# A change to a kernel

A Trainium2 kernel in raw Bass. Each change is traced through the code before it is run; then its result is given, and at the end why.

## The inputs

From the reference program:

~~~python
D_MODEL = 1024
BATCH = 1
SEQ = 1024
DEPTH = 1
DEC_BATCH = 8
DEC_SEQ = 4
PAST_LEN = 8192
PAGE_SIZE = 128
DN_HEADS = 8
DN_HEAD_DIM = 64
DN_WIDTH = DN_HEADS * DN_HEAD_DIM
QKV_DIM = 3 * DN_WIDTH
CONV_W = 4
DN_CHUNK = 64
S5_GROUP_CH = 16
S5_WIDTH = D_MODEL // 2
S5_GROUPS = S5_WIDTH // S5_GROUP_CH
S5_STATE = 64
IN_COLS = QKV_DIM + DN_WIDTH + 2 * DN_HEADS + S5_WIDTH + 2 * D_MODEL
MOE_GROUPS = 4
EXPERTS_PER_GROUP = 8
N_EXPERTS = MOE_GROUPS * EXPERTS_PER_GROUP
TOP_K = 2
EXPERT_FF = 256
RMS_EPS = 1e-6
L2_EPS = 1e-6
kernel_name = 'hybrid_gdn_s5_hmoe_step'
~~~

The reference program's inputs, by name, type and shape:

~~~text
x_prompt: float32 [1, 1024, 1024]
x_sample: float32 [8, 4, 1024]
state_conv: float32 [1, 8, 3, 1536]
state_delta: float32 [1, 8, 8, 64, 64]
state_ssm_re: float32 [1, 8, 32, 64]
state_ssm_im: float32 [1, 8, 32, 64]
norm_mix_w: float32 [1, 1024]
w_in: float32 [1, 1024, 4624]
conv_w: float32 [1, 4, 1536]
a_log: float32 [1, 8]
dt_bias: float32 [1, 8]
head_norm_w: float32 [1, 64]
w_a_up: float32 [1, 512, 1024]
s5_lambda_re: float32 [1, 32, 64]
s5_lambda_im: float32 [1, 32, 64]
s5_log_step: float32 [1, 32]
s5_b_re: float32 [1, 32, 64, 16]
s5_b_im: float32 [1, 32, 64, 16]
s5_c_re: float32 [1, 32, 16, 64]
s5_c_im: float32 [1, 32, 16, 64]
s5_d: float32 [1, 512]
w_glu: float32 [1, 512, 512]
w_b_up: float32 [1, 512, 1024]
w_o: float32 [1, 1024, 1024]
norm_ffn_w: float32 [1, 1024]
w_router_coarse: float32 [1, 1024, 4]
w_router_fine: float32 [1, 1024, 32]
w_expert_up: float32 [1, 32, 1024, 512]
w_expert_down: float32 [1, 32, 256, 1024]
norm_final_w: float32 [1024]
~~~

## The kernel

This version passes the check below. Parts that the changes do not touch are left out, as marked.

~~~python
from contextlib import ExitStack
import concourse.bass as bass
from concourse import mybir
F32 = mybir.dt.float32
I32 = mybir.dt.int32
ALU = mybir.AluOpType
ACT = mybir.ActivationFunctionType
AX = mybir.AxisListType.X
D = 1024
SEQ = 1024
NB, TS = 8, 4
NS = NB * TS
NT = SEQ + NS
KD = D // 128
TT_ = (NT + 127) // 128
# ... lines 16 to 26 left out
L = 8
K5 = SEQ // L
KS = K5 + NB
NG, EG = 4, 8
E = NG * EG
FF = 256
EPS = 1e-6
NTILE = (2 * NT + E * 127) // 128
# ... lines 35 to 50 left out
def hybrid_step(nc, x_p, x_s, st_conv, st_delta, st_re, st_im, norm_mix, w_in, conv_w, a_log, dt_bias, head_norm,
# ... lines 52 to 55 left out
    with ctx:
# ... lines 57 to 74 left out
        h2_d = dram("h2_d", (NT, D))
        x_d = dram("x_d", (E * 128, D))
        idx_d = dram("idx_d", (NTILE * 128, 1))
        y_d = dram("y_d", (NTILE * 128, D))
# ... lines 79 to 89 left out
        arena = sb("arena", [128, ARENA])
        def at(off, *dims):
            n = 1
            for d in dims:
                n *= d
            v = arena[:, off:off + n]
            if len(dims) == 2:
                return v.rearrange("p (a b) -> p a b", a=dims[0])
            if len(dims) == 3:
                return v.rearrange("p (a b c) -> p a b c", a=dims[0], b=dims[1])
            return v
# ... lines 101 to 106 left out
        R = STG + 2 * L * KS
        xt = [at(R + i * D, D) for i in range(TT_)]
        xsq = at(R + TT_ * D, D)
        scale_of = [at(R + (TT_ + 1) * D + 128 * i, 128) for i in range(2)]
# ... lines 111 to 175 left out
        r += HP * NT
        KN, VN = at(r, HP, NC_, C), at(r + 4096, HP, NC_, C)
        r += 8192
        NA = at(r, C, C)
        PRo = r + 4096
        PR = at(PRo, 2048)
        gc_row = at(ARENA - 1124, SEQ)
        TP = at(r + 6144, C, C)
        S2 = [at(r + 6144 + i * 512, HP, 128) for i in range(2)]
        TB_ORDER = (3, 0, 1, 2)
        NAb = at(r, 2 * (HC * C + HC)).rearrange("p (s x) -> p s x", s=2)
        TPb = at(r + 6144, 2 * (HC * C + HC)).rearrange("p (s x) -> p s x", s=2)
        TB = [at(o, NC_, 128) for o in (r, r + 2048, r + 4096, R + 6400)]
        Td = [at(o, 8, 128) for o in (r + 14336, r + 6144)]
        NAz = [at(r + 7168 + i * 1024, 8, 128) for i in range(2)]
        QTm = [at(r + 9216 + i * 512, 512) for i in range(2)]
        r += 10240
        KQ = at(r, HP, NC_, C)
        G0, G1, chunk_on = at(r, NT), at(r + NT, NT), at(r + 2 * NT, SEQ)
        r += 4096
        assert r <= ARENA, (r, ARENA)
        W_O = at(0, KD, D)
        WAU = at(WR, 4, D)
        MIX = at(R, KD, NT)
        q = R + 8448 + HP * NT
        WBU = at(q, 4, D)
        x1 = at(q, TT_, D)
        GT = [[at(q + 9216 + (2 * i + j) * NT, NT) for j in range(2)] for i in range(2)]
        ZT = [at(q + 9216 + 4 * NT, NT), at(q + 9216 + 5 * NT, NT)]
        SQ2, RN2 = [at(R + i * NT, NT) for i in range(2)], [at(R + (2 + i) * NT, NT) for i in range(2)]
        OSN = at(ARENA - 1124, HP, 128)
        Y2 = at(q + 8192 + 10240, 4, NT)
        assert q + 18432 + 4 * NT <= ARENA
        NWE = 3
        WU = [at(i * 6144, KD, 2 * FF) for i in range(NWE)]
        WD = [at(i * 6144 + 4096, 2, D) for i in range(NWE)]
        q2 = NWE * 6144
        xg = [at(q2 + i * D, D) for i in range(2)]
        xgT = [at(q2 + 2048 + i * D, KD, 128) for i in range(2)]
        yo = [at(q2 + 4096 + i * D, D) for i in range(2)]
        gact = [at(q2 + 6144 + i * FF, FF) for i in range(2)]
        hact = [at(q2 + 6656 + i * FF, FF) for i in range(2)]
        hactT = [at(q2 + 7168 + i * 256, 2, 128) for i in range(2)]
        assert q2 + 7680 <= q
        JF = at(2 * TT_ * D, D)
        q += 9216
        h2T = [at(q + i * D, KD, 128) for i in range(2)]
        WRr = at(q + 2048, KD, 36)
# ... lines 224 to 232 stand in the diff
        q += D
        off = [q]
        def small(*dims):
            n = 1
            for d in dims:
                n *= d
            off[0] += n
            return at(off[0] - n, *dims)
        lg, lf = small(TT_, NG), small(TT_, NG, EG)
        m4, p4, ohg, sc4 = small(TT_), small(TT_), small(TT_, NG), small(TT_, NG)
        fs, fm, oh8, sc8 = small(TT_, EG), small(TT_, EG), [small(TT_, EG) for _ in range(2)], small(TT_, EG)
        m8, w12, e2 = [small(TT_) for _ in range(2)], [small(TT_) for _ in range(2)], small(TT_)
        E12 = [small(TT_, NG, EG) for _ in range(2)]
        Mt, Pfx, slot, sc32 = small(TT_, E), small(TT_, E), small(TT_, E), small(TT_, E)
        tot, tiles, incl, before, cnt, e_slot = [small(E) for _ in range(6)]
        zero = sb("zero", [128, 128])
        te_i = sb("te_i", [1, NTILE + 1], I32)
        NOV = NTILE - E
        SKIP = 8192.0
        pos, y_pos = small(2, TT_), small(TT_)
# ... lines 253 to 258 stand in the diff
        N1 = sb("N1", [128, 4, HP, NC_])
        gcP = sb("gcP", [128, 2, C])
        dlB = sb("dlB", [128, HP, NC_])
        abp = sb("abp", [H, 4])
        VS = sb("VS", [128, 3, TS, NB])
        CV = sb("CV", [128, 2, 3 + 3 * NB])
        st = sb("st", [128, 8])
        P = ctx.enter_context(nc.psum_tensor("P", [128, 8, 512], F32))
        s_const = sem("s_const")
        s_par = sem("s_par")
        s_par2 = sem("s_par2")
        s_xsq = sem("s_xsq")
        s_xs = sem("s_xs")
        s_w = [sem(f"s_wr{i}") for i in range(NWR)]
        s_job = sem("s_job")
        s_jev = sem("s_jev")
        s_6 = sem("s_6")
        s_6f = sem("s_6f")
        s_7 = sem("s_7")
        s_7f = sem("s_7f")
        s_dve = sem("s_dve")
        s_act = sem("s_act")
        s_stg = [sem("s_stg0"), sem("s_stg1")]
        s_ud = sem("s_ud")
        s_U = sem("s_U")
        s_disc = sem("s_disc")
        s_disca = sem("s_disca")
        s_P7 = sem("s_P7")
        s_Wp = sem("s_Wp")
        s_HB = sem("s_HB")
        s_y5 = sem("s_y5")
        s_ygd = sem("s_ygd")
        s_ygT = sem("s_ygT")
        s_gl = sem("s_gl")
        s_y2 = [sem("s_y2a"), sem("s_y2b")]
        s_fin = sem("s_fin")
        s_ctz = sem("s_ctz")
        s_CT = sem("s_CT")
        s_gla = sem("s_gla")
        s_glu = sem("s_glu")
        s_gluo = sem("s_gluo")
        s_out = sem("s_out")
        s_free = sem("s_free")
        s_abp = sem("s_abp")
        s_ab = sem("s_ab")
        s_ab2 = sem("s_ab2")
        s_gcd = sem("s_gcd")
        s_pairm = sem("s_pairm")
        s_pair = sem("s_pair")
# ... lines 308 to 340 left out
        s_rf = sem("s_rf")
        s_sm = sem("s_sm")
        s_o2 = sem("s_o2")
        s_os = sem("s_os")
        s_wau = sem("s_wau")
        s_wbu = sem("s_wbu")
        s_gt = [sem("s_gt0"), sem("s_gt1")]
        s_ya = sem("s_ya")
        s_yf = sem("s_yf")
        s_mix = sem("s_mix")
        s_wo = sem("s_wo")
        s_xr = [sem("s_xr0"), sem("s_xr1")]
        s_x = [sem(f"s_xt{i}") for i in range(3)] + s_z + s_gt + s_xr
        s_wb = sem("s_wb")
        s_wt = sem("s_wt")
        s_x1 = sem("s_x1")
        s_sq3 = sem("s_sq3")
        s_h2 = sem("s_h2")
        s_h2d = [sem("s_h2d0"), sem("s_h2d1")]
        s_h2s = [s_ygd, s_U]
        H2S = [16 * L * 4, 16 * L]
        s_io = sem("s_io")
        s_ex = sem("s_ex")
        s_exa = sem("s_exa")
        s_M = sem("s_M")
        s_pos = sem("s_pos")
        s_zid = sem("s_zid")
        s_sct = sem("s_sct")
        s_idn = sem("s_idn")
        s_idx = sem("s_idx")
        s_te = sem("s_te")
        s_yz = sem("s_yz")
        s_wd = [sem(f"s_wd{i}") for i in range(NWE)]
        s_xg = [sem("s_xg0"), sem("s_xg1")]
        s_up = sem("s_up")
        s_ga = sem("s_ga")
        s_ha = sem("s_ha")
        s_dn = sem("s_dn")
        s_yoa = sem("s_yoa")
        s_yov = sem("s_yov")
        s_yod = [sem("s_yod0"), sem("s_yod1")]
        s_yg = [sem(f"s_yg{i}") for i in range(3)]
        s_acc = sem("s_acc")
        s_sqf = sem("s_sqf")
        s_yout = sem("s_yout")
        s_yst = [sem("s_yst0"), sem("s_yst1")]
        s_wf = sem("s_wf")
        s_out4 = s_yst + [s_wo, s_wf]
        STORED = (0, 0, 16, 16)
# ... lines 390 to 395 stand in the diff
        s_qsd = [sem("s_qsd0"), sem("s_qsd1")]
        s_inv = sem("s_inv")
        s_na = sem("s_na")
        s_naz = [sem("s_naz0"), sem("s_naz1")]
        s_db = sem("s_db")
        s_dr = sem("s_dr")
        s_kzz = sem("s_kzz")
        s_vs = sem("s_vs")
        s_px = sem("s_px")
        s_cvo = [sem("s_cvo0"), sem("s_cvo1")]
        N7_X = 3 + 4 + L + 6
        N7_Y = GA // 2
        N_CONST = 16
        COL_Z, COL_AB = QKV, QKV + DN
        COL_U = COL_AB + 2 * H
        COL_G = COL_U + SW
        JOBS = [("u", j) for j in range(4)] + [("z", j) for j in range(4)] + [("g", j) for j in range(8)]
        N_JOBS_S5 = len(JOBS)
        J_W, J_Y = 5, 12
        AB = len(JOBS)
        JOBS += [("ab", 0)] + [(kind, 0) for kind in "qkv"] + [(kind, hp) for hp in range(1, HP) for kind in "qk"]
        JOBS += [("v", hp) for hp in range(1, HP)]
        N_JOBS_QKV = len(JOBS)
        JOBS += [("g", 8 + j) for j in range(8)]
        N_JOBS = len(JOBS)
        QSTEPS = range(AB, N_JOBS_QKV + 2)
        def job_col(kind, j):
            return {"u": COL_U, "z": COL_Z, "g": COL_G, "q": 0, "k": DN, "v": 2 * DN}[kind] + 128 * j
        def w_count(n):
            return 16 * (n // NWR + 1 + (n >= AB and n % NWR == AB % NWR))
        def up_count(i):
            return w_count(max(n for n in range(N_JOBS) if n % NWR == i % NWE)) + 16 * (i // NWE + 1)
        def post1(m):
            return JOBS[m] if AB < m < N_JOBS_QKV else None
        def f_tile(m):
            kind, hp = JOBS[m]
            return {"q": 0, "k": HP, "v": 2 * HP}[kind] + hp
# ... lines 433 to 438 stand in the diff
            return P[:, 2 * (p // 2):2 * (p // 2) + 2, :]
        w_view = w_in[0].rearrange("(k p) n -> p k n", p=128)
        def QK_COUNT(m):
            return sum(kind != "v" for kind, _ in JOBS[AB + 1:m + 1])
        def KZ_COUNT(m):
            return sum(kind != "q" for kind, _ in JOBS[AB + 1:m + 1])
        n7_scan = N7_X + N7_Y + 1 + 12 + sum({"q": 1 + 1, "k": 1 + 2 + 2 + 1, "v": 1 + 2 + 1}[k] for k, _ in
                                       JOBS[AB + 1:N_JOBS_QKV]) + 2 * HP
        def N7_R(i):
            return n7_scan + NC_ + i + 1
        def expert_tiles(eng, run):
            run(0, E)
            eng.wait_ge(s_te, 1)
            count = eng.value_load(te_i[0:1, NTILE:NTILE + 1], min_val=0, max_val=NTILE)
            for lo in range(E, NTILE, TGROUP):
                with eng.If(count > lo):
                    run(lo, lo + TGROUP)
        X_PARTS, Z_PARTS = 4, 8
        EARLY = NWE
        sent = {}
        block = ctx.enter_context(nc.Block())
        @block.gpsimd
        def _(pool):
            link = Count(pool, s_const)
            link(pool.memset(shift_id[:], 0.0))
            link(pool.affine_select(out=shift_id[:], in_=shift_id[:], compare_op=ALU.not_equal, fill=1.0, base=0,
                                    pattern=[[-1, 128 + (L - 1) * GC]], channel_multiplier=1))
            link(pool.memset(cst[:, 0:1], EPS))
            link(pool.memset(cst[:, 1:2], PI / 2))
            link(pool.memset(cst[:, 2:3], 1.0))
            link(pool.memset(head_ones[:], 0.0))
            link(pool.memset(head_ones[0:64, 0:64], 1.0))
            link(pool.memset(head_ones[64:128, 64:128], 1.0))
            link(pool.memset(head_sel[:], 0.0))
            link(pool.affine_select(out=head_sel[:], in_=head_sel[:], compare_op=ALU.not_equal, fill=1.0, base=0,
                                    pattern=[[-2, HP], [-1, 2], [0, 64]], channel_multiplier=1))
            link(pool.memset(later[:], 1.0))
            link(pool.affine_select(out=later[:], in_=later[:], compare_op=ALU.is_ge, fill=0.0, base=-1,
                                    pattern=[[1, 128]], channel_multiplier=-1))
            link(pool.memset(ones[:], 1.0))
            link(pool.memset(zero[:], 0.0))
            pool.sem_inc(s_yz, 1)
            for b in range(2):
                link(pool.memset(stage[b].rearrange("p (s k) -> p s k", s=L)[:, 0:L - TS, K5:KS], 0.0))
            pl = Count(pool, s_pool)
            pool.wait_ge(s_HB, 1)
            for d in range(2):
                pl(pool.memset(Hz[d], 0.0))
# ... lines 487 to 519 left out
                    pl(pool.memset(ring[b], 0.0))
            pool.sem_inc(s_rings, 1)
            for c in range(NC_):
                for ring, src, q, used in ((KB, KN, 1, s_wT), (VB, VN, 0, s_vu), (KDr, KN, 2, s_ou)):
                    if c >= 2:
                        pool.wait_ge(used, c - 1)
                    for b in range(2):
                        h = slice(64 * b, 64 * b + 64)
                        ins = pool.tensor_tensor(ring[c % 2][h, :, h], src[h, :, c, :],
                                                 N1[h, q, :, c].unsqueeze(2).broadcast_to([64, HP, 64]), ALU.mult)
                        if b == 0:
                            pl(ins)
                    ins.then_inc(s_kb, 1)
                    pool.wait_ge(s_kb, 3 * c + 1 + (KB, VB, KDr).index(ring))
            pool.wait_ge(s_mix, 1)
            pl(pool.iota(tok_i[:], pattern=[[128, TT_]], base=0, channel_multiplier=1))
            pl(pool.iota(des_i[:], pattern=[[1, NTILE]], base=0, channel_multiplier=0))
            pl(pool.memset(idx_n[:], 0.0))
            pool.sem_inc(s_io, 1)
            pool.wait_ge(s_yz, 1 + 16 * (X_PARTS + Z_PARTS))
            for i in range(TT_):
                n = rows(i)
                pool.wait_ge(s_h2, i + 1)
                pool.wait_ge(s_pos, i + 1)
                for j in range(2):
                    pool.indirect_dma_start(x_d, bass.IndirectOffsetOnAxis(pos_i[0:n, j, i:i + 1], 0), h2[i % 2][0:n, :],
                                            None, bounds_check=E * 128 - 1, oob_is_err=False).then_inc(s_h2d[i % 2], 16)
            for b in range(2):
                pool.wait_ge(s_h2d[b], 32 * ((TT_ + 1 - b) // 2))
            def further_rows():
                pool.wait_ge(s_zid, 16)
                for b in range(2):
                    pool.wait_ge(s_h2s[b], H2S[b] + 16 * ((TT_ + 1 - b) // 2))
                for i in range(TT_):
                    n = rows(i)
                    for j in range(2):
                        pool.indirect_dma_start(idx_d, bass.IndirectOffsetOnAxis(ypos_i[0:n, j, i:i + 1], 0),
                                                tokf[0:n, i:i + 1], None).then_inc(s_sct, 16)
                pool.wait_ge(s_idx, 1)
            def run(lo, hi):
                if lo == E:
                    further_rows()
                for i in range(lo, hi):
                    if i >= 2:
                        pool.wait_ge(s_xgT7, i - 1)
                        pool.wait_ge(s_xgT6, i - 1)
                    if i < E:
                        pool.dma_start(xg[i % 2], x_d[128 * i:128 * i + 128, :]).then_inc(s_xg[i % 2], 16)
# ... lines 568 to 576 stand in the diff
                    pool.wait_ge(s_job, N_JOBS + (p - GDEPTH) // 2 + 1)
# ... lines 578 to 586 stand in the diff
            def bank6():
                if n6[0]:
                    pe.wait_ge(s_6f, n6[0])
                n6[0] += 1
                return P[:, 6, :]
            def bank7():
                if n7[0]:
                    pe.wait_ge(s_7f, n7[0])
                n7[0] += 1
                return P[:, 7, :]
            def job(n, between=None):
                pe.wait_ge(s_w[n % NWR], w_count(n))
                if n >= 2:
                    pe.wait_ge(s_jev, n - 1)
                if post1(n - 2) and JOBS[n - 2][0] != "v":
                    pe.wait_ge(s_ssr, QK_COUNT(n - 2))
                b = NBK * (n % 2)
                w = wring[n % NWR]
                p = 64 if JOBS[n][0] == "ab" else 128
                for k in range(KD):
                    f, l = k == 0, k == KD - 1
                    for j in range(NBK):
                        m = pe.matmul(P[0:p, b + j, 0:TBK], w[:, k, 0:p], hT[:, k, TBK * j:TBK * j + TBK], start=f, stop=l)
                    if l:
                        m.then_inc(s_job, 1)
                    if between:
                        between(k)
            pe.wait_ge(s_const, 2)
            pe.wait_ge(s_par, 16 * 5)
            pe.transpose(bank6()[:, 0:65], PARN[0:65, :], ident[0:65, 0:65]).then_inc(s_6, 1)
            def first_job(j, k0):
                if (j, k0) == (0, 0):
                    pe.wait_ge(s_w[0], w_count(0))
                for k in range(k0, k0 + 4):
                    m = pe.matmul(P[:, j, 0:TBK], wring[0][:, k, :], hT[:, k, TBK * j:TBK * j + TBK], start=k == 0,
                                  stop=k == KD - 1)
                if (j, k0) == (NBK - 1, 4):
                    m.then_inc(s_job, 1)
            for i in range(TT_):
                n = rows(i)
                b = 6 - 2 * (i % 2)
                pe.wait_ge(s_xs, i + 1)
                pe.wait_ge(s_6f, max(i, 1))
                for k in range(KD):
                    m = pe.matmul(P[:, b + k // 4, 128 * (k % 4):128 * (k % 4) + n], xt[i][0:n, 128 * k:128 * k + 128],
                                  scale_of[i % 2][0:n, 0:n], start=True, stop=True)
                m.then_inc(s_6, 1)
                if i in (4, 5):
# ... lines 635 to 751 left out
            def samples(m):
                pe.wait_ge(s_vs, m - AB)
                pe.transpose(bank7()[0:NS, 0:128], VS[:, "qkv".index(JOBS[m][0])].rearrange("p t n -> p (t n)"),
# ... lines 755 to 930 left out
            def router(i):
# ... lines 932 to 934 left out
                for k in range(KD):
                    m = pe.matmul(bank[0:n, 0:NG + E], h2T[i % 2][:, k, 0:n], WRr[:, k, :], start=k == 0, stop=k == KD - 1)
                m.then_inc(s_6, 1)
            def places(i):
                pe.wait_ge(s_M, i + 1)
                bank = bank6()
                m = pe.matmul(bank[:, 0:E], later[:], Mt[:, i, :], start=True, stop=i == 0)
                if i > 0:
                    m = pe.matmul(bank[:, 0:E], ones[:], Pfx[:, i, :], start=False, stop=True)
                if i == TT_ - 1:
                    m = pe.matmul(bank[:, E:2 * E], ones[:], tot, start=True, stop=True)
# ... lines 946 to 972 left out
                                         ident)
                    m.then_inc(s_b, 1)
            def down(i):
                pe.wait_ge(s_hat, i + 1)
                pe.wait_ge(s_wd[i % NWE], 16 * (i // NWE + 1))
                if i >= 2:
                    pe.wait_ge(s_yoa, i - 1)
                    pe.wait_ge(s_yov, i - 1)
                b = 2 + 2 * (i % 2)
                for o in range(2):
                    for k in range(2):
                        m = pe.matmul(P[:, b + o, :], hactT[i % 2][:, k, :], WD[i % NWE][:, k, 512 * o:512 * o + 512],
                                      start=k == 0, stop=k == 1)
                m.then_inc(s_dn, 1)
            def run(lo, hi):
                if lo == E:
                    pe.wait_ge(s_idn, 16)
                    pe.transpose(bank6()[:, 0:NTILE], idx_n[:], ident[0:NTILE, 0:NTILE]).then_inc(s_6, 1)
                gathered(lo)
                for i in range(lo, hi):
                    pe.wait_ge(s_w[i % NWE], up_count(i))
                    pe.wait_ge(s_xgT6, i + 1)
                    pe.wait_ge(s_xgT7, i + 1)
                    if i >= 2:
                        pe.wait_ge(s_ha, i - 1)
                    for k in range(KD):
                        m = pe.matmul(P[:, i % 2, :], xgT[i % 2][:, k, :], WU[i % NWE][:, k, :], start=k == 0,
                                      stop=k == KD - 1)
                    m.then_inc(s_up, 1)
                    if i + 1 < hi:
                        gathered(i + 1)
                    if i > lo:
                        down(i - 1)
                    pe.wait_ge(s_ha, i + 1)
                    bank = bank6()
                    for k in range(2):
                        m = pe.transpose(bank[:, 128 * k:128 * k + 128], hact[i % 2][:, 128 * k:128 * k + 128], ident)
                    m.then_inc(s_6, 1)
                down(hi - 1)
                pe.wait_ge(s_yoa, hi)
                pe.wait_ge(s_yov, hi)
            expert_tiles(pe, run)
            pe.wait_ge(s_mix, 2)
            for p, i in enumerate(ORDER):
                if not summed_by_pe(p):
                    continue
                for o in range(2):
                    pe.matmul(bank_sum(p)[:, o, :], ident, x1[:, i, 512 * o:512 * o + 512], start=True, stop=False)
# ... lines 1021 to 1027 stand in the diff
        def _(dve):
            link = Count(dve, s_dve)
            n6 = [0]
            def bank6():
                n6[0] += 1
                dve.wait_ge(s_6, n6[0])
                return P[:, 6, :]
            def read6(ins):
                ins.then_inc(s_6f, 1)
                dve.wait_ge(s_6f, n6[0])
            for d in range(2):
                link(dve.memset(CTp[d], 0.0))
            dve.sem_inc(s_ctz, 1)
            read6(dve.tensor_copy(par[:], bank6()[:, 0:65]))
            def h_tile(i):
                n = rows(i)
                b = 6 - 2 * (i % 2)
                v = P[:, b:b + 2, :].rearrange("p a (k t) -> p (a k) t", k=4)[:, :, 0:n]
                dve.wait_ge(s_6, 2 + i)
                dve.tensor_tensor(hT[:, :, 128 * i:128 * i + n], v,
                                  par[:, W_MIX:W_MIX + KD].unsqueeze(2).broadcast_to([128, KD, n]),
                                  ALU.mult).then_inc(s_6f, 1)
                dve.wait_ge(s_6f, 2 + i)
            dve.wait_ge(s_const, 2)
            for i in range(TT_):
                n = rows(i)
                a = 4 * (i % 2)
                dve.wait_ge(s_xsq, 2 * (i + 1))
                link(dve.reciprocal(st[0:n, a + 3:a + 4], st[0:n, a + 2:a + 3]))
                dve.tensor_scalar(scale_of[i % 2][0:n, 0:n], ident[0:n, 0:n], st[0:n, a + 3:a + 4], None,
                                  ALU.mult).then_inc(s_xs, 1)
                dve.wait_ge(s_xs, i + 1)
                if i >= 1:
                    h_tile(i - 1)
            h_tile(TT_ - 1)
            n6[0] = 1 + TT_
            q = [SM[0:GA, i, :] for i in range(12)]
            lr, li = LAM[0:GA, 0, :], LAM[0:GA, 1, :]
            dve.wait_ge(s_par2, 16 * (11 + 2 * GA))
            dve.wait_ge(s_disca, 1)
            dtb = LAM[0:GA, 2, 0:2].unsqueeze(2).broadcast_to([GA, 2, 64])
            v2 = lambda t: t.rearrange("p (b s) -> p b s", b=2)
            link(dve.tensor_tensor(v2(q[0]), v2(lr), dtb, ALU.mult))
            link(dve.tensor_tensor(v2(q[1]), v2(li), dtb, ALU.mult))
            link(dve.tensor_scalar(q[2], q[1], 1 / (2 * PI), MAGIC, ALU.mult, ALU.add))
            link(dve.tensor_scalar(q[2], q[2], MAGIC, None, ALU.subtract))
            for part in (6.28125, 0.0019350051879882812, 3.0199159819567e-07):
                link(dve.scalar_tensor_tensor(q[1], q[2], -part, q[1], ALU.mult, ALU.add))
            link(dve.tensor_scalar(q[1], q[1], 3.1415925, -3.1415925, ALU.min, ALU.max))
# ... lines 1077 to 1108 left out
            small = (sq[:, 2, :], sq[:, 3, :])
            link(dve.memset(Pw[0][:, 0, :], 1.0))
            link(dve.memset(Pw[1][:, 0, :], 0.0))
            for j in range(L):
                cmul([Pw[d][:, j + 1, :] for d in range(2)], [Pw[d][:, j, :] for d in range(2)], ab, small)
# ... lines 1114 to 1126 left out
            cmul(un[1], un[0], un[0], small)
            cmul(un[2], un[1], un[1], small)
            cmul(un[1], un[2], un[2], small)
# ... lines 1130 to 1132 left out
            def powers(m):
# ... lines 1134 to 1138 left out
                if 2 * m < K5:
                    cmul(nxt, cur, cur, small)
# ... lines 1141 to 1262 left out
            def invert(lo, hi):
# ... lines 1264 to 1269 left out
                for i in range(lo, hi):
# ... lines 1271 to 1425 left out
            def router(i):
# ... lines 1427 to 1430 left out
                read6(dve.tensor_copy(lf[0:n, i].rearrange("p a b -> p (a b)"), bk[0:n, NG:NG + E]))
# ... lines 1432 to 1434 left out
            link(dve.tensor_scalar(desf, tilef[:, 0:EG], -1.0, float(EG), ALU.mult, ALU.add))
            link(dve.tensor_scalar(e_slot, tilef[:, 0:E], 128.0, None, ALU.mult))
# ... lines 1437 to 1441 left out
            def choose(i):
# ... lines 1443 to 1445 left out
                first_largest(group, lg[:, i, :], m4[:, c], sc4[:, i, :], e2[:, c], NG)
# ... lines 1447 to 1449 left out
                first_largest(oh8[0][:, i, :], fs[:, i, :], m8[0][:, c], sc8[:, i, :], e2[:, c], EG)
                link(dve.scalar_tensor_tensor(fm[:, i, :], oh8[0][:, i, :], -1e30, fs[:, i, :], ALU.mult, ALU.add))
                link(dve.tensor_reduce(m8[1][:, c], fm[:, i, :], AX, ALU.max))
                first_largest(oh8[1][:, i, :], fm[:, i, :], m8[1][:, c], sc8[:, i, :], e2[:, c], EG)
# ... lines 1454 to 1463 left out
            def places(i):
                bk = bank6()
                link(dve.tensor_scalar(sc32[:, 0, :], bk[:, 0:E], 128.0, SKIP, ALU.is_ge, ALU.mult))
                ins = dve.tensor_tensor(slot[:, i, :], bk[:, 0:E], e_slot, ALU.add)
                if i < TT_ - 1:
                    read6(ins)
                else:
                    link(ins)
                    read6(dve.tensor_copy(cnt, bk[:, E:2 * E]))
# ... lines 1473 to 1479 left out
            for i in range(TT_):
# ... lines 1481 to 1496 left out
                if i >= 2:
                    dve.wait_ge(s_h2d[i % 2], 32 * (i // 2))
                    dve.wait_ge(s_h2s[i % 2], H2S[i % 2] + 16 * (i // 2))
                    dve.wait_ge(s_7, N7_R(i - 2))
                dve.scalar_tensor_tensor(h2[i % 2][0:n, :], x1[0:n, i, :], st[0:n, a + 3:a + 4], WB[0:n, :], ALU.mult,
                                         ALU.mult).then_inc(s_h2, 1)
            places(TT_ - 2)
            router(TT_ - 1)
            choose(TT_ - 1)
            places(TT_ - 1)
            bc = lambda t, n: t.unsqueeze(2).broadcast_to([128, TT_, n])
            dve.tensor_tensor(sc4, lg, bc(m4, NG), ALU.subtract).then_inc(s_ex, 1)
            dve.tensor_tensor(m8[1], m8[1], m8[0], ALU.subtract).then_inc(s_ex, 1)
            dve.wait_ge(s_ex, 2)
            def mixing_weights():
                dve.wait_ge(s_exa, 2)
                link(dve.tensor_reduce(p4, sc4, AX, ALU.add))
                link(dve.tensor_scalar(e2, m8[1], 1.0, None, ALU.add))
                link(dve.tensor_tensor(p4, p4, e2, ALU.mult))
                link(dve.reciprocal(w12[0], p4))
                link(dve.tensor_tensor(w12[1], w12[0], m8[1], ALU.mult))
            def further_tiles():
                link(dve.tensor_scalar(tiles, cnt, 1 / 128, 63.5 / 128, ALU.mult, ALU.add))
                link(dve.tensor_scalar(tiles, tiles, MAGIC, MAGIC, ALU.add, ALU.subtract))
                link(dve.tensor_scalar(tiles, tiles, 1.0, 0.0, ALU.subtract, ALU.max))
                link(dve.tensor_tensor_scan(incl, ones[:, 0:E], tiles, 0.0, ALU.mult, ALU.add))
                link(dve.tensor_tensor(before, incl, tiles, ALU.subtract))
            def owners(h):
                nt = NOV // 2
                t = slice(nt * h, nt * h + nt)
                done = sc32[0:1, 0:nt, :]
                link(dve.tensor_tensor(done, incl[0:1].unsqueeze(1).broadcast_to([1, nt, E]),
                                       tilef[0:1, t].unsqueeze(2).broadcast_to([1, nt, E]), ALU.is_le))
                link(dve.tensor_reduce(o_te[0:1, t], done, AX, ALU.add))
            def tile_table():
                link(dve.tensor_scalar(o_te[0:1], o_te[0:1], float(E - 1), None, ALU.min))
                link(dve.tensor_copy(te_i[:, E:NTILE], o_te[0:1]))
                link(dve.tensor_scalar(incl, incl, float(E), None, ALU.add))
                link(dve.tensor_copy(te_i[:, NTILE:NTILE + 1], incl[0:1, E - 1:E]))
                link(dve.tensor_scalar(before, before, 128.0, 128.0 * (E - 1), ALU.mult, ALU.add))
            def result_rows(j):
                e_of = lambda v: v.unsqueeze(1).broadcast_to([128, TT_, E])
                link(dve.tensor_tensor(sc32, g(E12[j]), e_of(e_slot), ALU.mult))
                link(dve.tensor_reduce(e2, sc32, AX, ALU.add))
                link(dve.tensor_tensor(sc32, g(E12[j]), e_of(before), ALU.mult))
                link(dve.tensor_reduce(y_pos, sc32, AX, ALU.add))
                link(dve.tensor_tensor(y_pos, y_pos, e2, ALU.subtract))
                link(dve.tensor_scalar(y_pos, y_pos, SKIP, None, ALU.subtract))
# ... lines 1545 to 1550 stand in the diff
                    dve.wait_ge(s_up, i - 1)
                dve.tensor_copy(xgT[i % 2][:, 0:4].rearrange("p a b -> p (a b)"), bk).then_inc(s_xgT6, 1)
                dve.wait_ge(s_xgT6, i + 1)
                dve.sem_inc(s_6f, 1)
            def down(i):
                dve.wait_ge(s_dn, i + 1)
                if i >= 2:
                    dve.wait_ge(s_yod[i % 2], 16 * (i // 2))
                dve.tensor_copy(yo[i % 2][:, 512:1024], P[:, 3 + 2 * (i % 2), :]).then_inc(s_yov, 1)
            def run(lo, hi):
                if lo == E:
                    read6(dve.tensor_copy(idx_i[:], bank6()[:, 0:NTILE]))
                    dve.sem_inc(s_idx, 1)
                gathered(lo)
                for i in range(lo, hi):
                    if i + 1 < hi:
                        gathered(i + 1)
                    dve.wait_ge(s_ga, i + 1)
                    dve.tensor_tensor(hact[i % 2], gact[i % 2], P[:, i % 2, FF:2 * FF], ALU.mult).then_inc(s_ha, 1)
                    if i == 1:
                        mixing_weights()
                        further_tiles()
                    if i == 2:
                        owners(0)
                        owners(1)
                        tile_table()
                    if i in (3, 4):
                        result_rows(i - 3)
                    if i == 4:
                        dve.sem_inc(s_te, 1)
                    if i == 6:
                        for p in range(1, TT_, 2):
                            for j in range(2):
                                m = dve.tensor_scalar(DG[:, 2 * (p // 2) + j, :], ident, w12[j][:, ORDER[p]:ORDER[p] + 1], None,
                                                      ALU.mult)
                        m.then_inc(s_mix, 1)
                    if i > lo:
                        down(i - 1)
                    bk = bank6()
                    dve.tensor_copy(hactT[i % 2].rearrange("p a b -> p (a b)"), bk[:, 0:2 * 128]).then_inc(s_hat, 1)
                    dve.wait_ge(s_hat, i + 1)
                    dve.sem_inc(s_6f, 1)
                down(hi - 1)
            expert_tiles(dve, run)
            dve.wait_ge(s_wf, 16)
            def combine(p):
                i = ORDER[p]
# ... lines 1598 to 1605 stand in the diff
                n = rows(i)
                a = 4 * (p % 2)
                dve.wait_ge(s_sqf, 2 * (p + 1))
                link(dve.reciprocal(st[0:n, a + 3:a + 4], st[0:n, a + 2:a + 3]))
                if p >= 4:
                    dve.wait_ge(s_out4[p % 4], STORED[p % 4] + 16 * (p // 4))
                o = bank_sum(p).rearrange("p a b -> p (a b)") if summed_by_pe(p) else x1[0:n, i, :]
                dve.scalar_tensor_tensor(yout[p % 4][0:n], o, st[0:n, a + 3:a + 4], WF[0:n, :], ALU.mult,
                                         ALU.mult).then_inc(s_yout, 1)
            for p in range(0, TT_, 2):
                combine(p)
                if p > 0:
                    normed(p - 1)
                normed(p)
        @block.scalar
        def _(act):
            link = Count(act, s_act)
            n7 = [0]
            nstg = [0]
            pending = [[], []]
            def bank7():
                n7[0] += 1
                act.wait_ge(s_7, n7[0])
                return P[:, 7, :]
            def read7(ins):
                ins.then_inc(s_7f, 1)
                act.wait_ge(s_7f, n7[0])
            def stage_free():
                for sm, value in pending[nstg[0] % 2]:
                    act.wait_ge(sm, value)
                pending[nstg[0] % 2] = []
                return stage[nstg[0] % 2]
            def send(sems, *copies):
                b = nstg[0] % 2
                for dst, src in copies:
                    act.dma_start(dst, src).then_inc(sems[b], 16)
                    sent[sems[b]] = sent.get(sems[b], 0) + 16
                pending[b].append((sems[b], sent[sems[b]]))
                nstg[0] += 1
            def spill(dst, width):
                send(s_stg, (dst, stage[nstg[0] % 2][:, 0:width]))
            blocks3 = lambda v: v.rearrange("p (a b) -> p a b", a=NBK)
            def evacuate(n, func):
                act.wait_ge(s_job, n + 1)
                o = stage_free()
                b = NBK * (n % 2)
                act.activation(blocks3(o[:, 0:NT]), P[:, b:b + NBK, 0:TBK], func).then_inc(s_jev, 1)
                act.wait_ge(s_jev, n + 1)
# ... lines 1654 to 1661 left out
            for i in range(TT_):
# ... lines 1663 to 1669 left out
                act.activation(st[0:n, a + 2:a + 3], st[0:n, a:a + 1], ACT.Sqrt, scale=1.0 / D,
# ... lines 1671 to 1785 left out
            for n in QSTEPS:
# ... lines 1787 to 1809 left out
                if post1(m):
# ... lines 1811 to 1826 left out
                    act.activation(VS[:, "qkv".index(kind)].rearrange("p t n -> p n t"),
# ... lines 1828 to 1838 left out
                if post1(m):
# ... lines 1840 to 1842 left out
                    send(s_qsd, (qs_d["qkv".index(kind)].rearrange("t n f -> (t n) f")[:, 128 * hp:128 * hp + 128],
# ... lines 1844 to 1937 left out
            for i in range(TT_):
# ... lines 1939 to 1945 left out
                act.activation(junk[0:n, :], x1[0:n, i, :], ACT.Square, accum_out=st[0:n, a:a + 1]).then_inc(s_sq3, 1)
                act.wait_ge(s_sq3, 2 * i + 1)
                act.activation(st[0:n, a + 2:a + 3], st[0:n, a:a + 1], ACT.Sqrt, scale=1.0 / D,
# ... lines 1949 to 1961 left out
            def down(i):
                act.wait_ge(s_dn, i + 1)
                if i >= 2:
                    act.wait_ge(s_yod[i % 2], 16 * (i // 2))
# ... lines 1966 to 1968 left out
                act.dma_start(y_d[128 * i:128 * i + 128, :], yo[i % 2]).then_inc(s_yod[i % 2], 16)
            def run(lo, hi):
                gathered(lo)
                for i in range(lo, hi):
# ... lines 1973 to 1976 left out
                    if i + 1 < hi:
# ... lines 1978 to 1980 left out
                down(hi - 1)
            act.wait_ge(s_yz, 1 + 16 * (X_PARTS + Z_PARTS))
            expert_tiles(act, run)
            for p, i in enumerate(ORDER):
                n = rows(i)
                a = 4 * (p % 2)
                if summed_by_pe(p):
                    act.wait_ge(s_job, N_JOBS + p // 2 + 1)
                    o = bank_sum(p).rearrange("p a b -> p (a b)")
# ... lines 1990 to 1996 left out
                act.activation(st[0:n, a + 2:a + 3], st[0:n, a:a + 1], ACT.Sqrt, scale=1.0 / D,
                               bias=cst[0:n, 0:1]).then_inc(s_sqf, 1)
        @block.sync
        def _(sp):
# ... lines 2001 to 2037 left out
            def cleared(rows_, count):
                sp.wait_ge(s_yz, 1)
                sp.dma_start(rows_.rearrange("(p t) d -> p (t d)", p=128).rearrange("p (a b) -> p a b", b=128),
                             zero[:].unsqueeze(1).broadcast_to([128, count * D // 128 // 128, 128])).then_inc(s_yz, 16)
            for n in range(8, J_Y + 3):
                weights(n)
                if 9 <= n < 9 + X_PARTS:
                    part = E * 128 // X_PARTS
# ... lines 2046 to 2062 left out
            for n in range(N_JOBS_S5, N_JOBS_QKV):
# ... lines 2064 to 2067 left out
                if AB < n <= AB + Z_PARTS:
                    part = (NTILE - E) * 128 // Z_PARTS
                    first = 128 * E + part * (n - AB - 1)
                    cleared(y_d[first:first + part], part)
# ... lines 2072 to 2160 left out
            for i in range(TT_):
# ... lines 2162 to 2165 left out
                if i == 1:
                    sp.dma_start(WB, norm_ffn.broadcast_to([128, D])).then_inc(s_wb, 16)
                    sp.dma_start(WRr[:, :, 0:NG], w_rc[0].rearrange("(k p) n -> p k n", p=128)).then_inc(s_wb, 16)
                    sp.dma_start(WRr[:, :, NG:NG + E], w_rf[0].rearrange("(k p) n -> p k n", p=128)).then_inc(s_wb, 16)
                if i >= 1:
                    sp.wait_ge(s_h2, i)
                    sp.dma_start(h2_d[128 * i - 128:128 * i, :], h2[(i - 1) % 2]).then_inc(s_h2s[(i - 1) % 2], 16)
            sp.wait_ge(s_h2, TT_)
            sp.dma_start(h2_d[128 * (TT_ - 1):NT, :], h2[(TT_ - 1) % 2][0:rows(TT_ - 1), :]).then_inc(s_h2s[(TT_ - 1) % 2], 16)
            sp.dma_start(WF, norm_final.rearrange("(a d) -> a d", a=1).broadcast_to([128, D])).then_inc(s_wf, 16)
            sp.wait_ge(s_io, 1)
            sp.dma_start(idx_d.rearrange("(t p) a -> t (p a)", p=128), idx_n[:]).then_inc(s_zid, 16)
            def expert(i):
# ... lines 2179 to 2181 left out
                e = i if i < E else sp.value_load(te_i[0:1, i:i + 1], min_val=0, max_val=E - 1)
# ... lines 2183 to 2189 left out
            def run(lo, hi):
                if lo == E:
                    sp.wait_ge(s_sct, 16 * 2 * TT_)
                    sp.dma_start(idx_n[:], idx_d.rearrange("(t p) a -> t (p a)", p=128)).then_inc(s_idn, 16)
                for i in range(max(lo, EARLY), hi):
                    expert(i)
            expert_tiles(sp, run)
            for p, i in enumerate(ORDER):
                sp.wait_ge(s_yout, p + 1)
                dst = y_p[0, 128 * i:128 * i + 128, :] if i < 8 else y_s.rearrange("b t d -> (b t) d")
                sp.dma_start(dst, yout[p % 4][0:rows(i), :]).then_inc(s_out4[p % 4], 16)
# ... lines 2201 to 2208 left out
_OUTS = [(1, SEQ, D), (NB, TS, D), (1, 1, 3, QKV), (1, 1, H, DH, DH), (1, 1, G, P5), (1, 1, G, P5),
         (1, NB, 3, QKV), (1, NB, H, DH, DH), (1, NB, G, P5), (1, NB, G, P5)]
def kernel(**inputs):
# ... lines 2212 to 2224 left out
    return tuple(r.results[0][f"out_{i}_dram"] for i in range(len(_OUTS)))
~~~

## The check

Each version is built for the chip and then run in the instruction-level simulator with its race detector on. The run must end, and the outputs must be finite and agree with the reference within bounds. A version can fail by a data race, a semaphore race, a deadlock, NaN or inf, wrong values, a read of memory that it has not written, or a refusal by the build. The simulator fills memory that was never written with NaN and refuses most reads of bytes that still belong to an earlier tile.

## Change 1, to the kernel above

~~~diff
--- before.py
+++ after.py
@@ -224,9 +224,10 @@
         yg = [at(i * D, D) for i in range(2 * TT_)]
         xr = [at(q + 2336 + i * D, D) for i in range(2)]
         h2 = [at(q + 4384 + i * D, D) for i in range(2)]
-        yout = [at(q + 4384 + i * D, D) for i in range(4)]
+        yout = [at(6144 + i * D, D) for i in range(4)]
         DG = h2T[0]
-        junk = yout[2]
+        junk = at(q + 6432, D)
+        early_rows = [at(o, D) for o in (q + 1024,) + tuple(q + 2336 + i * D for i in range(6)) + (q + 9504,)]
         WF = at(q + 8480, D)
         q += 9504
         WB = at(q, D)
@@ -253,6 +254,7 @@
         pos_i, ypos_i, idx_i, tok_i, des_i = [small(n).bitcast(I32) for n in (2 * TT_, 2 * TT_, NTILE, TT_, NTILE)]
         pos_i = pos_i.rearrange("p (a b) -> p a b", a=2)
         ypos_i = ypos_i.rearrange("p (a b) -> p a b", a=2)
+        ylate_i = small(2 * TT_).bitcast(I32).rearrange("p (a b) -> p a b", a=2)
         tokf, desf, tilef, idx_n, o_te = small(TT_), small(EG), small(NTILE), small(128)[0:NTILE], small(NOV)
         assert off[0] <= ARENA, off[0]
         PX = sb("PX", [128, 4, 2, C])
@@ -390,6 +392,7 @@
         GDEPTH = 5
         s_yg5 = s_yg + s_h2d
         GATHERED = [0, 0, 0] + [32 * ((TT_ + 1 - b) // 2) for b in range(2)]
+        GATHERED[3] += 16 * 8
         s_hat = sem("s_hat")
         s_xgT6 = sem("s_xgT6")
         s_xgT7 = sem("s_xgT7")
@@ -433,6 +436,10 @@
         def rows(i):
             return min(128, NT - 128 * i)
         ORDER = [TT_ - 1] + list(range(TT_ - 1))
+        SOON = (2, 4, 6, 8)
+        CUT = 28
+        def rows_of(p, j):
+            return early_rows[2 * SOON.index(p) + j] if p in SOON else yg[2 * ORDER[p] + j]
         def summed_by_pe(p):
             return p % 2 == 1
         def bank_sum(p):
@@ -568,9 +575,19 @@
                     else:
                         pool.indirect_dma_start(xg[i % 2], None, h2_d, bass.IndirectOffsetOnAxis(idx_i[:, i:i + 1], 0)
                                                 ).then_inc(s_xg[i % 2], 16)
+                if hi == E:
+                    for b in range(2):
+                        pool.wait_ge(s_yod[b], 16 * CUT // 2)
+                        pool.wait_ge(s_h2s[b], H2S[b] + 16 * ((TT_ + 1 - b) // 2))
+                    for p in SOON:
+                        for j in range(2):
+                            pool.indirect_dma_start(rows_of(p, j), None, y_d[0:CUT * 128, :],
+                                                    bass.IndirectOffsetOnAxis(ypos_i[:, j, ORDER[p]:ORDER[p] + 1], 0),
+                                                    bounds_check=CUT * 128 - 1, oob_is_err=False).then_inc(s_h2d[0], 16)
                 for b in range(2):
                     pool.wait_ge(s_yod[b], 16 * hi // 2)
             expert_tiles(pool, run)
+            pool.wait_ge(s_h2d[0], GATHERED[3])
             for p, i in enumerate(ORDER):
                 n = rows(i)
                 if p >= GDEPTH and summed_by_pe(p - GDEPTH):
@@ -578,9 +595,15 @@
                 elif p >= GDEPTH:
                     pool.wait_ge(s_acc, (p - GDEPTH) // 2 + 1)
                 for j in range(2):
-                    pool.indirect_dma_start(yg[2 * i + j][0:n], None, y_d,
-                                            bass.IndirectOffsetOnAxis(ypos_i[0:n, j, i:i + 1], 0)
-                                            ).then_inc(s_yg5[p % GDEPTH], 16)
+                    if p in SOON:
+                        pool.indirect_dma_start(rows_of(p, j), None, y_d,
+                                                bass.IndirectOffsetOnAxis(ylate_i[:, j, i:i + 1], 0),
+                                                bounds_check=NTILE * 128 - 1, oob_is_err=False
+                                                ).then_inc(s_yg5[p % GDEPTH], 16)
+                    else:
+                        pool.indirect_dma_start(rows_of(p, j)[0:n], None, y_d,
+                                                bass.IndirectOffsetOnAxis(ypos_i[0:n, j, i:i + 1], 0)
+                                                ).then_inc(s_yg5[p % GDEPTH], 16)
         @block.tensor
         def _(pe):
             n6, n7 = [0], [0]
@@ -1021,7 +1044,7 @@
                 pe.wait_ge(s_yg5[p % GDEPTH], GATHERED[p % GDEPTH] + 32 * (p // GDEPTH + 1))
                 for j in range(2):
                     for o in range(2):
-                        m = pe.matmul(bank_sum(p)[:, o, :], DG[:, 2 * (p // 2) + j, :], yg[2 * i + j][:, 512 * o:512 * o + 512],
+                        m = pe.matmul(bank_sum(p)[:, o, :], DG[:, 2 * (p // 2) + j, :], rows_of(p, j)[:, 512 * o:512 * o + 512],
                                       start=False, stop=j == 1)
                 m.then_inc(s_job, 1)
         @block.vector
@@ -1545,6 +1568,9 @@
                 link(dve.scalar_tensor_tensor(y_pos, pos[:, j, :], SKIP, y_pos, ALU.is_ge, ALU.mult))
                 link(dve.tensor_tensor(y_pos, y_pos, pos[:, j, :], ALU.add))
                 link(dve.tensor_copy(ypos_i[:, j, :], y_pos))
+                link(dve.tensor_scalar(e2, y_pos, float(CUT * 128), SKIP, ALU.is_lt, ALU.mult))
+                link(dve.tensor_tensor(y_pos, y_pos, e2, ALU.add))
+                link(dve.tensor_copy(ylate_i[:, j, :], y_pos))
             def gathered(i):
                 bk = bank6()
                 if i >= 2:
@@ -1598,8 +1624,8 @@
                 n = rows(i)
                 dve.wait_ge(s_yg5[p % GDEPTH], GATHERED[p % GDEPTH] + 32 * (p // GDEPTH + 1))
                 o = x1[0:n, i, :]
-                link(dve.scalar_tensor_tensor(o, yg[2 * i][0:n], w12[0][0:n, i:i + 1], o, ALU.mult, ALU.add))
-                dve.scalar_tensor_tensor(o, yg[2 * i + 1][0:n], w12[1][0:n, i:i + 1], o, ALU.mult,
+                link(dve.scalar_tensor_tensor(o, rows_of(p, 0)[0:n], w12[0][0:n, i:i + 1], o, ALU.mult, ALU.add))
+                dve.scalar_tensor_tensor(o, rows_of(p, 1)[0:n], w12[1][0:n, i:i + 1], o, ALU.mult,
                                          ALU.add).then_inc(s_acc, 1)
             def normed(p):
                 i = ORDER[p]
~~~

### Trace

1. Diff hunk by hunk.
 - Hunk 1: `yout` moves to words 6144 to 10240 of the arena; `junk` becomes `at(q + 6432, D)`; eight `early_rows` buffers appear in the tail region.
 - Hunk 2: `ylate_i`, 18 int32 words per partition.
 - Hunk 3: `GATHERED[3] += 16 * 8`, for `s_h2d[0]`.
 - Hunk 4: `SOON`, `CUT = 28`, `rows_of`.
 - Hunk 5: eight early gathers on gpsimd after the first 32 tiles, then a wait on `s_h2d[0]`.
 - Hunk 6: late gathers through `ylate_i` for `SOON`, plain gathers otherwise.
 - Hunks 7 and 9: PE and DVE read `rows_of(p, j)`.
 - Hunk 8: DVE computes `ylate_i`.

2. Sizes. NT = 1056, TT_ = 9, NTILE = 6176 // 128 = 48, E = 32. `ORDER = [8, 0, 1, 2, 3, 4, 5, 6, 7]`. `SOON` p = 2, 4, 6, 8 gives i = 1, 3, 5, 7, all with 128 rows.

3. Do the `early_rows` overlap anything live? With q taken at that line, the offsets are 1024, 2336, 3360, 4384, 5408, 6432, 7456 and 9504. They cover `h2T[1]`, `xr[0..1]`, `h2[0..1]`, the two former upper `yout` slots and WB. `DG = h2T[0]` ends at q + 1024, WRr lies at 2048 to 2336, and WF at 8480 to 9504. None of these last three is touched. `junk` at 6432 equals the former `yout[2]` address and is now `early_rows[5]`. Its printed use is the x1 square, which precedes the experts; the destination of the final squares is in lines left out, though `JF` exists at 18432.

4. Are `h2` and WB finished with before the early gather? Pool has waited for `s_h2d[b]` at 160 and 128, and now waits `s_h2s[b], H2S[b] + 16 * ((TT_ + 1 - b) // 2)`. All readers of h2 by DMA have therefore landed. WB is read by the DVE instruction that increments `s_h2`, and Pool waited on that through i = 8. That closes these buffers against the readers named.

5. Is the early source ready? `pool.wait_ge(s_yod[b], 16 * CUT // 2)` is 224, that is 14 stores per parity, tiles 0 to 27. ACT waits `s_yod[i % 2], 16 * (i // 2)` before reusing a yo slot, so tile 28 cannot contribute to the count of tile 26. The gather source is `y_d[0:3584]`, and stores of tiles 28 to 31 start at row 3584. `ypos_i` is written at i = 3 and 4, while the stored tile 27 needs DVE's later `down`, so the index is ordered too.

6. Does every row get written once? Positions below 3584 arrive early; larger ones are dropped by `bounds_check=CUT * 128 - 1`. `ylate_i` adds 8192 to positions below 3584, and these exceed 6143 and are dropped late. The others pass unchanged. The two sets are complementary. `e2` as scratch is free: `mixing_weights` ran at i = 1, and within `result_rows` the sum that used it is already complete.

7. Counts on `s_h2d[0]`. The scatter gives 160 and eight early gathers give 128, total 288 = `GATHERED[3]`. Pool waits for 288 before the final loop, so p = 3 then reaches 320 and p = 8 reaches 352. The earlier DVE waits on this semaphore need at most 128, and Pool's own wait of 160 precedes the early gathers. The arithmetic holds.

8. Now the moved `yout`. `yg[n] = at(n * 1024)`. `yout[0]` is 6144, which is `yg[6]`; `yout[1]` is 7168, `yg[7]`; `yout[2]` is 8192, `yg[8]`; `yout[3]` is 9216, `yg[9]`. Are those four row buffers released by `SOON`? The released ones are `yg[2 * i + j]` for i = 1, 3, 5, 7: numbers 2, 3, 6, 7, 10, 11, 14, 15. Numbers 6 and 7 are released. Numbers 8 and 9 belong to i = 4, and `ORDER[5]` is 4. p = 5 is not in `SOON`, so `rows_of(5, j)` returns `yg[8]` and `yg[9]`.

9. Is there an order that separates the uses? Trace each engine.
 - Pool: p = 0 to 4 are issued at once. p = 5 waits `s_acc` at 1 only, that is DVE's combine(0), then starts a DMA into `yg[8]` and `yg[9]`.
 - DVE: combine(0), normed(0); then combine(2), normed(1), normed(2). normed(2) writes `yout[2 % 4]` at 8192 to 9216. Its waits are `s_sqf` at 6; `if p >= 4` does not apply.
 - `s_sqf` at 6 depends on ACT through p = 2, which depends on the PE sum of p = 1 and on combine(2). These need gathers 1 and 2, not gather 5.
 So normed(2) may run before, during or after the gather of p = 5, and Pool does not wait for normed(2) or the store of `yout[2]`.

10. Can PE or the output store close it? PE reads `yg[8]` for p = 5 after `s_yg5[0]` reaches 64, with no wait on normed(2). sp's store of `yout[2]` waits `s_yout` at 3 only, so the gather can also overwrite bytes that the store is reading. normed(3) in the next trip repeats this with `yout[3]` and `yg[9]`; it needs PE's sum of p = 3, which precedes p = 5 on PE. No line orders these either. Semaphore waits are what orders a DMA with an engine, as the Trainium skill's DMA page says of completion, and none is present here.

11. Remaining places. `yout[0]` and `yout[1]` lie over WU/WD bytes, but normed(0) follows gather 0, which follows all `s_yod` stores, so the experts are done. The small area grows 18 words per partition against a total that rests on lines left out. The indirect operands keep the earlier form with `bounds_check`, as the x_d scatter has.

12. Weighing. Counts, indices and early buffers hold. The overlap of `yout[2]` and `yout[3]` with the p = 5 gather rows is unordered on every schedule, so a race report should come first. Wrong values would be the consequence without the detector. The forecast is a data race between the DVE write of normed(2) and the gather into `yg[8]`.

Verdict before the run: it fails with a data race (chance of passing: 4 in 100).

### Result

The version failed with a data race.

~~~text
RaceCondition: Single-core race (core 0)
WRITE(arena) without proper synchronization with prior op WRITE(arena) that updates s_yg0 to 48, but this WRITE only waited on s_yg0 >= 32. The prior op is SDMA packets on SWDGE queue 0 (qPoolDynamic) engines 0,1,2,3,4,5,6,7,8,9,10,11,12,13,14,15 (#68 on engine 0).
Prior Instruction I-840 :  PL DMACopy out=[dt.float32@arena_set+8192:[[50020, 128], [1, 1024]]] in=[dt.float32@y_d_set:[[1024, 6144], [1, 1024]], dt.int32@arena_set+48900:[[50020, 128], [1, 1]], R[Pool_last_index_838]] queue=qPoolDynamic mode=Copy oob_is_err=True cce_op=AluOpType.bypass single_packet=False ant_dge_precooked=False  update:S[s_yg0]+=16
Current Instruction I-9210 : DVE TensorScalarPtr wait:S[s_dve]>=882 out=[dt.float32@arena_set+8192:[[50020, 128], [1, 1024]]] in=[dt.float32@arena_set+27392:[[50020, 128], [1, 1024]], dt.float32@st_set+3:[[8, 128], [1, 1]], dt.float32@arena_set+44064:[[50020, 128], [1, 1024]]] op0=AluOpType.mult reverse0=False op1=AluOpType.mult reverse1=False apply_transpose=False is_tensor_scalar_addr=False is_scalar_tensor_tensor=True is_tensor_tensor_scan=False negate_second_output=False  update:S[s_yout]++1
~~~

## Trying a fix

Steps 8 to 10 found it. I-840, raising `s_yg0` to 48, is p = 5's first gather into `yg[8]` at 8192; I-9210 is `normed(2)` writing `yout[2]` there, knowing only 32. The repair tried here keeps all four `yout` buffers on numbers that `SOON` released.

~~~diff
--- before.py
+++ after.py
@@ -225,5 +225,5 @@
         xr = [at(q + 2336 + i * D, D) for i in range(2)]
         h2 = [at(q + 4384 + i * D, D) for i in range(2)]
-        yout = [at(6144 + i * D, D) for i in range(4)]
+        yout = [yg[n] for n in (6, 7, 10, 11)]
         DG = h2T[0]
         junk = at(q + 6432, D)
~~~

Numbers 6, 7, 10 and 11 belong to i = 3 and 5, whose rows now arrive in `early_rows`, so no final gather writes there. Words 10240 to 12288 are `WD[1]`, whose last reads precede the `s_dn` counts that the vector engine waited for. No count or space total changes. What remains is a fault after `normed(2)`, hidden so far, or one in left-out lines using `junk` or the small area; both look unlikely. Chance of passing: 88 in 100.

The patched version passed the check.

The pass confirms that the moved list removes both pairs, `yout[2]` with `yg[8]` and `yout[3]` with `yg[9]`, and that no later fault stops the run; the patched version was not run on a chip. It cures the fault by placement, adds no wait, and keeps the early gathers and the moved `yout`. The list is written by hand, so a change of `SOON` or `ORDER` has to revise it too.

## Why change 1 failed

The deciding rule is from the Trainium skill's DMA page: a completion semaphore orders a DMA with an engine, and these two writes have no wait between them. In the starting kernel `yout` stood at `q + 4384`, outside the `yg` rows, so a gather running ahead was harmless. A chip could be harmed too: the gather may overwrite the result before its store, or the result may overwrite rows that PE will sum (not run).

The trace in hindsight. The forecast was right. Steps 8 and 9 decided it and hold, and the message names their pair.

Step 3 left two matters unsettled. The destination of the final squares is in lines left out, and the last readers of `xr` and `h2T[1]` were not followed; the patched version keeps `early_rows` and `junk` unchanged and passes. Step 11 rests on left-out lines for the small area's total; the build succeeded. The further overlaps of step 10, `yout[3]` with `yg[9]` and the store of `yout[2]` against the gather, are not in the message; the patched version has neither.

To carry over. When output buffers move onto row buffers said to be freed, list which loop trips still fill or read each one, and find the chain of waits that orders every such access with the new writer, including trips that run ahead through a deep prefetch.
